# A change to a kernel

A Trainium2 kernel in raw Bass. Each change is traced through the code before it is run; then its result is given, and at the end why.

## The inputs

From the reference program:

~~~python
D_MODEL = 1024
BATCH = 1
SEQ = 256
DEPTH = 2
N_MIXERS = 2
N_A_LAYERS = (DEPTH + 1) // 2
N_B_LAYERS = DEPTH // 2
RMS_EPS = 1e-6
NEG_INF = -1e30
A_GROUPS = ((128, 1), (512, 4), (2048, 16))
A_N_GROUPS = len(A_GROUPS)
A_HEADS = 16
A_HEAD_DIM = D_MODEL // A_HEADS
A_WIDTH = A_HEADS * A_HEAD_DIM
A_IN_WIDTH = A_N_GROUPS * 3 * A_WIDTH
ROPE_THETA = 10000.0
B_HEADS = 4
B_KEY_DIM = D_MODEL // 2 // B_HEADS
B_VAL_DIM = D_MODEL // B_HEADS
B_QK_WIDTH = B_HEADS * B_KEY_DIM
B_V_WIDTH = B_HEADS * B_VAL_DIM
B_GATE_RANK = 16
B_GATE_TAU = 16.0
B_CHUNK = 64
B_IN_WIDTH = 2 * B_QK_WIDTH + 2 * B_V_WIDTH + 2 * B_GATE_RANK
FFN_HIDDEN = -(-8 * D_MODEL // (3 * 256)) * 256
DEPTH_2 = 1
CTX_LEN = 256
GRID_W = 64
ATTN_HEADS = 8
ATTN_KV_HEADS = 2
ATTN_GROUP = ATTN_HEADS // ATTN_KV_HEADS
HEAD_DIM = 128
ROPE_AXIS_DIM = HEAD_DIM // 2
Q_BLOCK = 128
GDN_HEADS = 8
GDN_DK = 128
GDN_DV = 128
GDN_CHUNK = 64
SHORT_CONV = 3
D_FF = 2816
FFN_CONV = 3
NORM_EPS = 1e-6
def setup_inputs(seed=0):
    out = dict(first_inputs(seed))
    for name, value in second_inputs(seed + 1).items():
        if name != "x":
            out[name + "_2"] = value
    return out
def setup_inputs(seed=0):
    import zlib
    import numpy as np
    out = dict(_drawn_inputs(seed))
    spreads = {}
    factors = {'a_q_norm': 8.0,
     'a_k_norm': 8.0,
     'b_gate_bias_f': 3.76,
     'b_gate_bias_b': 3.673,
     'b_out_norm': 15.504,
     'ctx_2': 19.087,
     'c_ctx_2': 10.196,
     'b_mod_2': 4.142,
     'q_norm_w_2': 200.0,
     'k_norm_w_2': 200.0,
     'a_log_2': 3.342,
     'gdn_norm_w_2': 41.039,
     'ffn_conv_b_2': 34.761}
    for name, (base, spread) in spreads.items():
        noise = np.random.default_rng([zlib.crc32(name.encode()), seed]).standard_normal(out[name].shape)
        drawn = base * np.exp(spread * noise) if base else spread * noise
        out[name] = jnp.asarray(drawn.astype(out[name].dtype))
    for name, factor in factors.items():
        out[name] = (out[name] * factor).astype(out[name].dtype)
    return out
~~~

## The kernel

This version passes the check below. Parts that the changes do not touch are left out, as marked.

~~~python
from contextlib import contextmanager
import concourse.bass as bass
from concourse import mybir
import numpy as np
F32 = mybir.dt.float32
F32R = mybir.dt.float32r
I32 = mybir.dt.int32
ALU = mybir.AluOpType
ACT = mybir.ActivationFunctionType
AX = mybir.AxisListType
P = 128
D = 1024
KT = D // P
SEQ = 256
TT = SEQ // P
EPS = 1e-6
CW = 512
HK = 4
A_GROUPS = ((128, 1), (512, 4), (2048, 16))
NG = len(A_GROUPS)
A_HEADS, A_HD = 16, 64
GLA_HEADS, GLA_DK, GLA_DV, GLA_RANK, GLA_TAU = 4, 128, 256, 16, 16.0
CHUNK = 64
NCH = SEQ // CHUNK
FF = 2816
FT = FF // P
N_FFC = FF // 256
NH2, KV2, HD2 = 8, 2, 128
GROUP2 = NH2 // KV2
GDN_HEADS, GDN_D = 8, 128
NT2 = 4
NK = 10
LEVELS = (1, 2, 4, 8, 16, 32)
GDN_PER = dict(pe=80, act=43, dve=50, pool=7)
# ... lines 35 to 67 left out
def attention_masks():
    i, j = np.arange(SEQ)[:, None], np.arange(SEQ)[None, :]
    m = [np.where((abs(i - j) <= w // 2) & ((i - j) % d == 0), 0, -1e30) for w, d in A_GROUPS]
    m = np.stack(m, 1).astype(np.float32)
    return np.ascontiguousarray(m.reshape(TT, P, NG, SEQ).transpose(1, 0, 2, 3)).reshape(P, -1)
class Counter:
    def __init__(self, nc, name):
        self.sem, self.name, self.n = nc.alloc_semaphore(name), name, 0
        self.var, self.per, self.top = None, 0, 0
    def inc(self, ins, by=1):
        ins.then_inc(self.sem, by)
        self.n += by
        return (self, self.n, self.var is not None)
    def now(self):
        return (self, self.n, self.var is not None)
    def back(self, k):
        return (self, max(self.n - k, 0), self.var is not None)
def w(eng, *marks):
    best = {}
    for m in marks:
        if m is not None and (m[0] not in best or best[m[0]][1] <= m[1]):
            best[m[0]] = m
    for c, v, moving in best.values():
        if moving and c.var is not None and c.per:
            eng.wait_ge(c.sem, c.var * c.per + v)
        elif v > 0:
            eng.wait_ge(c.sem, v)
def bc(ap, axis, n):
    ap = ap.unsqueeze(axis)
    shape = list(ap.shape)
    shape[axis] = n
    return ap.to_broadcast(shape)
def build(nc, ins, out, const_at, vec_at, row_at, stop=None):
    pe, act, dve, pool, sp = nc.tensor, nc.scalar, nc.vector, nc.gpsimd, nc.sync
    T, A, V, G = (Counter(nc, "s_" + n) for n in ("pe", "act", "dve", "pool"))
# ... lines 103 to 106 left out
    L = Counter(nc, "s_small")
    stored = Counter(nc, "s_stored")
    counters = [T, A, V, G, *raw_in, *hi_ok, *lo_ok, *used]
    def w_apart(eng, *marks):
        w(eng, *marks)
        if eng is dve:
            dve.memset(unused[:, 0:1], 0.0)
        elif eng is act:
            act.activation(unused[:, 3:4], unused[:, 1:2], ACT.Copy)
        else:
            pool.tensor_tensor(unused[:, 2:3], unused[:, 1:2], unused[:, 1:2], ALU.add)
    @contextmanager
    def loop(n, chunks, **per):
        names = dict(pe=T, act=A, dve=V, pool=G)
        each = {c: 0 for c in counters}
        each.update({names[k]: v for k, v in per.items()})
        each.update({c: chunks for c in (*hi_ok, *lo_ok, *used)})
        each.update({c: 32 * chunks for c in raw_in})
        with nc.Fori(0, n) as i:
            for c in counters:
                c.var, c.per, c.top = i, each[c], c.n
            yield i
            made = {c.name: (c.n - c.top, c.per) for c in counters}
            assert all(a == b for a, b in made.values()), f"increments per iteration: {made}"
            for c in counters:
                c.n, c.var = c.top + n * c.per, None
    at = [nc.sbuf_base + (-nc.sbuf_base) % 64]
    def place(name, shape, dt=F32, offset=None):
        n = int(np.prod(shape[1:]))
        t = nc.alloc_sbuf_tensor_at(name, shape, dt, offset=at[0] if offset is None else offset)
        if offset is None:
            at[0] += 4 * n
        return t
    ps = nc.alloc_psum_tensor("ps", [P, 8, 512], F32)
# ... lines 141 to 155 left out
    XS = 4 * KT * SEQ
# ... lines 157 to 159 left out
        def __init__(self, start=0, end=arena_n):
            self.at, self.end = start, end
        def __call__(self, *shape):
            n = int(np.prod(shape))
            v = wide[:, XS + self.at:XS + self.at + n]
            self.at += n
            assert self.at <= self.end, (self.at, self.end)
            names = "abcdef"[:len(shape)]
            if len(shape) > 1:
                v = v.rearrange(f"p ({' '.join(names)}) -> p {' '.join(names)}", **dict(zip(names, shape)))
            return v
    def const(name):
        a, b = const_at[name]
        return cst[:, a:b]
    def vcol(name):
        a, b = vec_at[name]
        return vec[:, a:b]
    def load_row(dst, name):
        a, b = row_at[name]
        L.inc(act.dma_start(dst, ins["rows"][a:b].partition_broadcast(P)), 16)
    ident = const("ident")
    def xh(k, t0, t1, seq=0):
        return xs[:, 2 * seq, k, t0:t1]
    def xl(k, t0, t1, seq=0):
        return xs[:, 2 * seq + 1, k, t0:t1]
    def request(source):
        if source is None:
            return
        for s in range(2):
# ... lines 189 to 195 left out
            lo_ok[s].inc(dve.tensor_tensor(wlo[:, s, 0:nk, :], raw[:, s, 0:nk, :],
                                           whi[:, s, 0:nk, :].bitcast(F32), ALU.subtract))
    def cols(wmat, c0, k0=0, nks=(HK, HK)):
        def source(s):
            nk, kk = nks[s], k0 + (nks[0] if s else 0)
            h = nk // 2
            return [((j * h, (j + 1) * h, 0, CW),
                     wmat[(kk + j * h) * P:(kk + (j + 1) * h) * P, bass.ds(c0, CW)].rearrange("(k p) n -> p k n", p=P))
                    for j in range(2)], nk
        return source
    def gate_up(wmat, c):
        def source(s):
            return [((0, HK, 256 * j, 256 * (j + 1)),
                     wmat[s * HK * P:(s + 1) * HK * P, bass.ds(c * 256 + j * FF, 256)].rearrange("(k p) n -> p k n", p=P))
                    for j in range(2)], HK
        return source
    def mm3(o, ahi, alo, bhi, blo, start, stop):
        pe.matmul(o, ahi, bhi, start=start, stop=False)
        pe.matmul(o, ahi, blo, start=False, stop=False)
        return pe.matmul(o, alo, bhi, start=False, stop=stop)
    def chunk_tok(banks, tiles=(0, 1), width=CW):
        for s in range(2):
            w(pe, hi_ok[s].now(), lo_ok[s].now())
            for b, t in zip(banks, tiles):
                for k in range(HK):
                    kk, t0 = s * HK + k, (t % 2) * P
                    i_ = mm3(ps[:, b, 0:width], xh(kk, t0, t0 + P, t // 2), xl(kk, t0, t0 + P, t // 2),
                             whi[:, s, k, 0:width], wlo[:, s, k, 0:width],
                             s == 0 and k == 0, s == 1 and k == HK - 1)
            m = used[s].inc(i_)
        return m
    def chunk_feat(banks, both=False):
        n = 2 * SEQ if both else SEQ
        for s in range(2):
            w(pe, hi_ok[s].now(), lo_ok[s].now())
            for mb, b in enumerate(banks):
                for k in range(HK):
                    kk = s * HK + k
                    if both:
                        rh, rl = xs[:, 0:4:2, kk, :], xs[:, 1:4:2, kk, :]
                    else:
                        rh, rl = xs[:, 0, kk, :], xs[:, 1, kk, :]
                    i_ = mm3(ps[:, b, 0:n], whi[:, s, k, mb * P:(mb + 1) * P],
                             wlo[:, s, k, mb * P:(mb + 1) * P], rh, rl,
                             s == 0 and k == 0, s == 1 and k == HK - 1)
            m = used[s].inc(i_)
        return m
    def settle(*engs):
        for e in engs or (pe, act, dve, pool):
            w(e, T.now(), A.now(), V.now(), G.now(), used[0].now(), used[1].now())
    def rsqrt(dst, src):
        w(dve, A.inc(act.activation(dst, src, ACT.Sqrt, bias=eps_col)))
        return V.inc(dve.reciprocal(dst, dst))
    def rstd_of(src, n, width, st, sq):
        for j in range(n):
            w(act, A.now())
            A.inc(act.activation(sq, src[:, j, :], ACT.Square, scale=width ** -0.5, accum_out=st[:, j:j + 1]))
        w(act, A.now())
        rsqrt(st[:, 0:n], st[:, 0:n])
    def to_split(src, seq, stage, scale=None, shift=None):
        read = [None, None]
        for g in range(KT // 2):
            b = g % 2
            w(pe, read[b])
            for j in range(2):
                for t in range(TT):
                    i_ = pe.transpose(ps[:, b, (j * 2 + t) * P:(j * 2 + t + 1) * P], src(t, 2 * g + j), ident)
            m = T.inc(i_)
            view = ps[:, b, :].rearrange("p (k n) -> p k n", k=2)
            stv = stage[:, b, :].rearrange("p (k n) -> p k n", k=2)
            w(dve, m, V.now())
            if scale is None:
                V.inc(dve.tensor_copy(stv, view))
            else:
                V.inc(dve.tensor_tensor(stv, view, bc(scale[:, 2 * g:2 * g + 2], 2, SEQ), ALU.mult))
            read[b] = V.now()
            if shift is not None:
                w(dve, V.now())
                V.inc(dve.tensor_tensor(stv, stv, bc(shift[:, 2 * g:2 * g + 2], 2, SEQ), ALU.add))
            w(act, V.now())
            hs = xs[:, 2 * seq, 2 * g:2 * g + 2, :]
            A.inc(act.activation(hs, stv, ACT.Copy))
            w(dve, A.now())
            V.inc(dve.tensor_tensor(xs[:, 2 * seq + 1, 2 * g:2 * g + 2, :], stv, hs.bitcast(F32), ALU.subtract))
        w(pe, A.now(), V.now())
    def norm_split(src, seq, c, scale, shift=None):
        st, sq, xn, stage = c(8), c(D), c(TT, D), c(2, 512)
        settle()
        rstd_of(src, TT, D, st, sq)
        w(dve, V.now())
        for t in range(TT):
            V.inc(dve.tensor_scalar(xn[:, t, :], src[:, t, :], st[:, t:t + 1], None, ALU.mult))
        w(pe, V.now())
        to_split(lambda t, k: xn[:, t, k * P:(k + 1) * P], seq, stage, scale, shift)
    def add_product(wmat, nxt, gate=None, tmp=None):
        for n in range(2):
            m = chunk_tok((2 * n, 2 * n + 1))
            request(cols(wmat, CW) if n == 0 else nxt)
            o = resid[:, :, n * CW:(n + 1) * CW]
            w(dve, m, V.now())
            if gate is None:
                V.inc(dve.tensor_tensor(o, o, ps[:, 2 * n:2 * n + 2, :], ALU.add))
            else:
                V.inc(dve.tensor_tensor(tmp, ps[:, 2 * n:2 * n + 2, :], bc(gate[:, n * CW:(n + 1) * CW], 1, TT), ALU.mult))
                w(dve, V.now())
                V.inc(dve.tensor_tensor(o, o, tmp, ALU.add))
    def ffn(w_up, w_down, nxt, conv=None, gate=None):
        settle()
        c = Carve(end=arena_n - 2 * FT * SEQ)
        tmp, val = c(2, 2, SEQ), c(2, 2, SEQ)
        yb, zb = (c(2, 4, SEQ), c(2, 4, SEQ)) if conv is not None else (None, None)
        prod = c(TT, CW)
        nv, na, ng = (4, 3, 1) if conv is not None else (2, 2, 0)
        def one(ci, par, after):
            b0 = 4 * par
# ... lines 311 to 314 left out
            up = ps[:, b0 + 2:b0 + 4, 0:SEQ]
            if conv is None:
                w(act, m, *two_ago)
                A.inc(act.activation(tmp[:, par, :, :], ps[:, b0:b0 + 2, 0:SEQ], ACT.Silu))
            else:
                y, z = yb[:, par, :, :], zb[:, par, :, :]
                taps = ccur[:, par, :].rearrange("p (a t b) -> p a t b", a=2, t=4)
                w(pool, *two_ago)
                G.inc(pool.tensor_copy(taps, conv[:, :, :, bass.ds(ci * 2, 2)]))
                tap = [[taps[:, q // 2, t, q % 2:q % 2 + 1] for t in range(4)] for q in range(4)]
                w(act, m, G.now(), *two_ago)
                for q in range(4):
                    i_ = act.activation(y[:, q, :], ps[:, b0 + q, 0:SEQ], ACT.Identity, scale=tap[q][1], bias=tap[q][3])
                A.inc(i_)
                w(dve, A.now(), V.now())
                for q in range(4):
                    dve.scalar_tensor_tensor(z[:, q, 1:SEQ], ps[:, b0 + q, 0:SEQ - 1], tap[q][0],
                                             y[:, q, 1:SEQ], ALU.mult, ALU.add)
                V.inc(dve.tensor_copy(z[:, :, 0:1], y[:, :, 0:1]))
                w(dve, V.now())
                for q in range(4):
                    dve.scalar_tensor_tensor(y[:, q, 0:SEQ - 1], ps[:, b0 + q, 1:SEQ], tap[q][2],
                                             z[:, q, 0:SEQ - 1], ALU.mult, ALU.add)
                V.inc(dve.tensor_copy(y[:, :, SEQ - 1:SEQ], z[:, :, SEQ - 1:SEQ]))
                w(act, V.now())
# ... lines 340 to 343 left out
            w(act, V.now())
            hs = hid[:, 0, bass.ds(ci * 2, 2), :]
            A.inc(act.activation(hs, val[:, par, :, :], ACT.Copy))
            w(dve, A.now())
            V.inc(dve.tensor_tensor(hid[:, 1, bass.ds(ci * 2, 2), :], val[:, par, :, :], hs.bitcast(F32), ALU.subtract))
        with loop((N_FFC - 1) // 2, 2, dve=2 * nv, act=2 * na, pool=2 * ng) as i:
            one(i * 2, 0, gate_up(w_up, i * 2 + 1))
            one(i * 2 + 1, 1, gate_up(w_up, i * 2 + 2))
# ... lines 352 to 354 left out
        for n in range(2):
            for j, (k0, nks) in enumerate(splits):
                for s in range(2):
                    w(pe, hi_ok[s].now(), lo_ok[s].now())
                    for t in range(TT):
                        for k in range(nks[s]):
                            kk = k0 + s * HK + k
                            i_ = mm3(ps[:, 2 * n + t, :], hid[:, 0, kk, t * P:(t + 1) * P],
                                     hid[:, 1, kk, t * P:(t + 1) * P], whi[:, s, k, :], wlo[:, s, k, :],
# ... lines 364 to 371 left out
            w(dve, m, V.now())
            if gate is not None:
                V.inc(dve.tensor_tensor(prod, pv, bc(gate[:, n * CW:(n + 1) * CW], 1, TT), ALU.mult))
                w(dve, V.now())
                pv = prod
            V.inc(dve.tensor_tensor(o, o, pv, ALU.add))
    def head_norm_rope(x, nh, hd, nt, cos, sin, dst, bufs, rope=True):
        sq, r, xn, a, b = bufs
        n = nt * nh
        g = sq[:, 0:n * hd]
        w(act, V.now(), G.now())
        A.inc(act.activation(g.rearrange("p (t m) -> p t m", t=nt), x, ACT.Square, scale=hd ** -0.5))
        w(dve, A.now())
        V.inc(dve.tensor_reduce(r[:, 0:n], g.rearrange("p (n d) -> p n d", d=hd), AX.X, ALU.add))
        w(act, V.now())
        rsqrt(r[:, 0:n], r[:, 0:n])
# ... lines 388 to 394 left out
        av, bv = (q[:, 0:n * hd].rearrange("p (t h d) -> p t h d", t=nt, d=hd) for q in (a, b))
        w_apart(pool, V.now())
        for t in range(nt):
            i_ = pool.tensor_tensor(av[:, t], xv[:, t], bc(cos[:, t, :], 1, nh), ALU.mult)
# ... lines 399 to 407 left out
        V.inc(i_)
        w_apart(pool, V.now(), G.now())
        for t in range(nt):
            i_ = pool.tensor_tensor(dst(t), av[:, t], bv[:, t], ALU.add)
        G.inc(i_)
        return done_psum
    def layer_a(nxt):
        w_in, w_out = ins["a_w_in"][0], ins["a_w_out"][0]
        c = Carve()
        q_k = c(2, NG, TT, D)
        vv = c(NG, TT, D)
        keep = c.at
        tabs = c(2, NG, 2, TT, A_HD)
        gains = c(2, NG, A_HD)
        sq = c(1024)
        bufs = (sq, c(16), c(1024), c(1024), sq)
        load_row(gains.rearrange("p a b c -> p (a b c)"), "a_gains")
        w(pool, L.now())
        cosv = const("cos_a").rearrange("p (t d) -> p t d", t=TT)
        sinv = const("sin_a").rearrange("p (t d) -> p t d", t=TT)
        for j in range(2):
            for g in range(NG):
                for t in range(TT):
                    G.inc(pool.tensor_tensor(tabs[:, 0, g, j, t, :], cosv[:, t, :], gains[:, j, g, :], ALU.mult))
                    for s_ in range(2):
                        o, i_ = slice(s_ * 32, s_ * 32 + 32), slice(32 - s_ * 32, 64 - s_ * 32)
                        G.inc(pool.tensor_tensor(tabs[:, 1, g, j, t, o], sinv[:, t, o], gains[:, j, g, i_], ALU.mult))
        w(dve, G.now())
        def chunk(g, j, nxt_, ends):
            kind, half, gi = j // 2, j % 2, bass.ds(g, 1)
            b0 = 2 * (j % 4)
            w(pe, *ends[max(j - 1, 0)])
            m = chunk_tok((b0, b0 + 1))
            request(nxt_)
            w(act, m)
            w(dve, m)
            x = ps[:, b0:b0 + 2, :]
            flat = "p a t d -> p (a t) d"
            if kind < 2:
                head_norm_rope(
                    x, 8, A_HD, TT, tabs[:, 0, gi, kind, :, :].rearrange(flat), tabs[:, 1, gi, kind, :, :].rearrange(flat),
                    lambda t: q_k[:, kind, gi, t, half * CW:(half + 1) * CW].rearrange("p a (h d) -> p (a h) d", d=A_HD),
                    bufs)
            else:
                A.inc(act.activation(vv[:, gi, :, half * CW:(half + 1) * CW].rearrange(flat), x, ACT.Copy))
            ends.append((V.now(), A.now()))
        with loop(NG - 1, 6, act=2 * 4 + 2, dve=4 * 4, pool=2 * 4) as g:
            ends = [(V.now(), A.now())]
            for j in range(6):
                chunk(g, j, cols(w_in, g * (3 * D) + (j + 1) * CW), ends)
        ends = [(V.now(), A.now())]
        for j in range(6):
            chunk(NG - 1, j, cols(w_in, (NG - 1) * 3 * D + (j + 1) * CW) if j < 5 else cols(w_out, 0), ends)
        c = Carve(-XS, -XS // 2)
        stg, kT = c(2, 6, P), c(6, P)
        qz = [c(6, P) for _ in range(2)]
        o = Carve(-XS // 2, 0)(TT, D)
        c = Carve(start=keep)
        S, E, ET = (c(2, NG * SEQ) for _ in range(3))
        mask = c(TT, NG * SEQ)
        mx, ngm, l, rl = (c(4) for _ in range(4))
        settle()
        w(act, V.now())
        L.inc(act.dma_start(mask.rearrange("p a b -> p (a b)"), ins["a_mask"]), 16)
        w(dve, L.now())
        for h in range(2):
            V.inc(dve.memset(qz[h][64 - 64 * h:128 - 64 * h, :, :], 0.0))
        scale = A_HD ** -0.5
        with loop(A_HEADS // 2, 0, pe=1 + 3 * 4, act=2 + 2 * 4, dve=1 + 5 * 4, pool=0) as hp:
            pair = bass.ds(hp * P, P)
            w(act, T.now())
            for kind in range(2):
                for g in range(NG):
                    i_ = act.activation(stg[:, kind, 2 * g:2 * g + 2, :], q_k[:, kind, g, :, pair], ACT.Copy)
            A.inc(i_)
            w(pe, A.now(), V.now())
            for kind in range(2):
                for j in range(6):
                    b = 2 * kind + j // 4
                    i_ = pe.transpose(ps[:, b, (j % 4) * P:(j % 4 + 1) * P], stg[:, kind, j, :], ident)
            tm = T.inc(i_)
            pq = ps[:, 0:2, :].rearrange("p a b -> p (a b)")
            pk = ps[:, 2:4, :].rearrange("p a b -> p (a b)")
            w(act, tm)
            A.inc(act.activation(kT.rearrange("p a b -> p (a b)"), pk[:, 0:768], ACT.Copy))
            w(dve, tm)
            for h in range(2):
                r = slice(64 * h, 64 * h + 64)
                i_ = dve.tensor_copy(qz[h][r].rearrange("p a b -> p (a b)"), pq[r, 0:768])
            V.inc(i_)
            w(pe, A.now(), V.now())
            state = {}
            def scores(u):
                h, t, par = u // 2, u % 2, u % 2
                b = 4 + 2 * par
                if u >= 2:
                    w(pe, state[u - 2]["out"])
                for g in range(NG):
                    i_ = pe.matmul(ps[:, b + g // 2, (g % 2) * SEQ:(g % 2 + 1) * SEQ], qz[h][:, 2 * g + t, :],
                                   kT[:, 2 * g:2 * g + 2, :], start=True, stop=True)
                w_apart(dve, T.inc(i_), A.now())
                sc = ps[:, b:b + 2, :].rearrange("p a b -> p (a b)")[:, 0:NG * SEQ]
                V.inc(dve.tensor_tensor_reduce(out=S[:, par, :], in0=sc, in1=mask[:, t, :], scale=1.0, scalar=-3e38,
                                               op0=ALU.add, op1=ALU.max, accum_out=mx[:, u:u + 1]))
                w(dve, V.now())
                V.inc(dve.tensor_scalar(ngm[:, u:u + 1], mx[:, u:u + 1], -scale, None, ALU.mult))
                w(act, V.now(), T.now())
                A.inc(act.activation(E[:, par, :], S[:, par, :], ACT.Exp, bias=ngm[:, u:u + 1], scale=scale,
                                     accum_out=l[:, u:u + 1]))
                state[u] = {"exp": A.now()}
            def values(u):
                h, t, par = u // 2, u % 2, u % 2
                b = 2 * par
                w(pe, state[u]["exp"])
                for j in range(6):
                    i_ = pe.transpose(ps[:, b + j // 4, (j % 4) * P:(j % 4 + 1) * P], E[:, par, j * P:(j + 1) * P], ident)
                tm = T.inc(i_)
                w(act, tm)
                A.inc(act.activation(ET[:, par, 0:512], ps[:, b, :], ACT.Copy))
                w(dve, tm, state[u]["exp"])
                V.inc(dve.tensor_copy(ET[:, par, 512:768], ps[:, b + 1, 0:256]))
                V.inc(dve.reciprocal(rl[:, u:u + 1], l[:, u:u + 1]))
                w(pe, A.now(), V.now())
                po = ps[:, 5 + 2 * par, 256:384]
                for j in range(6):
                    i_ = pe.matmul(po, ET[:, par, j * P:(j + 1) * P], vv[:, j // 2, j % 2, pair], start=(j == 0), stop=(j == 5))
                w(dve, T.inc(i_), V.now())
                state[u]["out"] = V.inc(dve.tensor_scalar(
                    o[:, t, bass.ds(hp * P + 64 * h, 64)], po[:, 64 * h:64 * h + 64], rl[:, u:u + 1], None, ALU.mult))
            for u in range(4):
                scores(u)
                if u:
                    values(u - 1)
            values(3)
        c = Carve()
        stage = c(2, 512)
        settle()
        to_split(lambda t, k: o[:, t, k * P:(k + 1) * P], 0, stage)
        add_product(w_out, nxt)
    def layer_b(nxt):
        w_in, w_out = ins["b_w_in"][0], ins["b_w_out"][0]
        QK, VW = GLA_HEADS * GLA_DK, GLA_HEADS * GLA_DV
        settle()
        c = Carve()
        qT, kT_ = c(GLA_HEADS, SEQ), c(GLA_HEADS, SEQ)
        v, r = c(TT, VW), c(TT, VW)
        la = c(2, GLA_HEADS * SEQ)
        wz = c(KT, 2 * GLA_RANK)
        z, zT = c(TT, 2 * GLA_RANK), c(2, SEQ)
        wg = c(2, QK)
        gain = c(VW)
        t1, t2 = c(2, GLA_HEADS * SEQ), c(2, GLA_HEADS * SEQ)
        w(act, V.now(), T.now(), G.now())
        L.inc(act.dma_start(wz, w_in[:, 2 * QK + 2 * VW:].rearrange("(k p) n -> p k n", p=P)), 16)
        L.inc(act.dma_start(wg[0:GLA_RANK, 0, :], ins["b_w_gate_f"][0]), 16)
        L.inc(act.dma_start(wg[0:GLA_RANK, 1, :], ins["b_w_gate_b"][0]), 16)
        load_row(gain, "b_out_norm")
        m = chunk_feat(range(0, 4))
        request(cols(w_in, CW))
        w(act, m)
        A.inc(act.activation(qT, ps[:, 0:4, 0:SEQ], ACT.Copy, scale=GLA_DK ** -0.5))
        m = chunk_feat(range(4, 8))
        request(cols(w_in, 2 * CW))
        w(act, m)
        A.inc(act.activation(kT_, ps[:, 4:8, 0:SEQ], ACT.Copy))
        for j in range(4):
            dst = (v, r)[j // 2]
            b0 = 2 * j
            w(pe, A.now())
            m = chunk_tok((b0, b0 + 1))
            request(cols(w_in, (3 + j) * CW) if j < 3 else cols(w_out, 0))
            w(act, m)
            o_ = dst[:, :, (j % 2) * CW:(j % 2 + 1) * CW]
            A.inc(act.activation(o_, ps[:, b0:b0 + 2, :], ACT.Copy if j < 2 else ACT.Silu))
        w(pe, L.now(), A.now(), V.now())
        for t in range(TT):
            for k in range(KT):
                pe.matmul(ps[:, t, 0:32], xs[:, 0, k, t * P:(t + 1) * P].bitcast(F32), wz[:, k, :], start=(k == 0), stop=False)
                i_ = pe.matmul(ps[:, t, 0:32], xs[:, 1, k, t * P:(t + 1) * P].bitcast(F32), wz[:, k, :], start=False, stop=(k == KT - 1))
        w(dve, T.inc(i_))
        V.inc(dve.tensor_copy(z, ps[:, 0:2, 0:32]))
        w(pe, V.now())
        for d in range(2):
            for t in range(TT):
                i_ = pe.transpose(ps[0:GLA_RANK, 2 + d, t * P:(t + 1) * P], z[:, t, 16 * d:16 * d + 16], ident)
        w(dve, T.inc(i_))
        V.inc(dve.tensor_copy(zT[0:GLA_RANK, :, :], ps[0:GLA_RANK, 2:4, 0:SEQ]))
        w(pe, V.now())
        for d in range(2):
            for h in range(GLA_HEADS):
                i_ = pe.matmul(ps[:, 4 + 2 * d + h // 2, (h % 2) * SEQ:(h % 2 + 1) * SEQ],
                               wg[0:GLA_RANK, d, h * P:(h + 1) * P], zT[0:GLA_RANK, d, :], start=True, stop=True)
        w(dve, T.inc(i_))
        bias = vcol("gla_bias").rearrange("p (d h) -> p d h", d=2)
        for d in range(2):
            i_ = dve.tensor_tensor(t1[:, d].rearrange("p (h n) -> p h n", h=4),
                                   ps[:, 4 + 2 * d:6 + 2 * d, :].rearrange("p b (h n) -> p (b h) n", h=2),
                                   bc(bias[:, d, :], 2, SEQ), ALU.add)
        w(act, V.inc(i_))
        A.inc(act.activation(t2, t1, ACT.Abs))
        w(act, A.now())
        A.inc(act.activation(t2, t2, ACT.Exp, scale=-1.0))
        w(act, A.now())
        A.inc(act.activation(t2, t2, ACT.Ln, bias=1.0))
        w(dve, A.now(), V.now())
        V.inc(dve.tensor_scalar(t1, t1, 0.0, 1.0 / GLA_TAU, ALU.min, ALU.mult))
        w(dve, V.now())
        V.inc(dve.scalar_tensor_tensor(la, t2, -1.0 / GLA_TAU, t1, ALU.mult, ALU.add))
        keepm = t1[:, 0, :]
        w(dve, V.now())
# ... lines 618 to 620 left out
        w(dve, V.now())
        V.inc(dve.tensor_tensor_scan(t2[:, 0, :], keepm, la[:, 0, :], 0.0, ALU.mult, ALU.add))
        V.inc(dve.tensor_tensor_scan(t2[:, 1, ::-1], keepm, la[:, 1, ::-1], 0.0, ALU.mult, ALU.add))
        w(dve, V.now())
        NB = GLA_HEADS * NCH
# ... lines 626 to 629 left out
        e34 = e3.rearrange("p d (n c) -> p d n c", c=CHUNK)
        last = [b4[:, 0, :, CHUNK - 1], b4[:, 1, :, 0]]
        for d in range(2):
            i_ = dve.tensor_tensor(e34[:, d], bc(last[d], 2, CHUNK), b4[:, d], ALU.subtract)
        V.inc(i_)
        w(act, V.now())
        for d in range(2):
            act.activation(dec[:, d, :], last[d], ACT.Exp)
        act.activation(e1, t2, ACT.Exp)
        act.activation(e2, t2, ACT.Exp, scale=-1.0)
        A.inc(act.activation(e3, e3, ACT.Exp))
        o = c(TT, VW)
        qd, kd, ke = c(2, SEQ), c(2, SEQ), c(2, SEQ)
        kt = [c(2, TT, P) for _ in range(2)]
        AT = c(TT, P)
        S = c(2, NCH, GLA_DV)
# ... lines 646 to 650 left out
        mf, mb = const("gla_f").bitcast(I32), const("gla_b").bitcast(I32)
        with loop(GLA_HEADS, 0, pe=4 + TT, act=1, dve=2 + 2 + 2 * (NCH - 1) + TT) as h:
            hs = bass.ds(h * SEQ, SEQ)
            hv = bass.ds(h * GLA_DV, GLA_DV)
            w(dve, T.now(), A.now(), V.now())
            for d in range(2):
                e = [x[:, d, hs] for x in (e1, e2, e3)]
                qh, kh = (x[:, bass.ds(h, 1), :].rearrange("p a n -> p (a n)") for x in (qT, kT_))
                dve.tensor_tensor(qd[:, d, :], qh, e[0], ALU.mult)
                dve.tensor_tensor(kd[:, d, :], kh, e[1], ALU.mult)
# ... lines 661 to 663 left out
            for d in range(2):
                for t in range(TT):
                    i_ = pe.transpose(ps[:, 0, (2 * d + t) * P:(2 * d + t + 1) * P], ke[:, d, t * P:(t + 1) * P], ident)
            w(act, T.inc(i_))
            for q in range(2):
                rr = slice(64 * q, 64 * q + 64)
                i_ = act.activation(kt[q][rr].rearrange("p a b c -> p (a b c)"), ps[rr, 0, :], ACT.Copy)
            A.inc(i_)
            for d in range(2):
                for t in range(TT):
                    i_ = pe.matmul(ps[:, 1, (2 * d + t) * P:(2 * d + t + 1) * P], kd[:, d, t * P:(t + 1) * P],
                                   qd[:, d, t * P:(t + 1) * P], start=True, stop=True)
            m = T.inc(i_)
            for d, mk in ((0, mf), (1, mb)):
                w_apart(dve, m, V.now())
                for t in range(TT):
                    i_ = dve.copy_predicated(AT[:, t, :], mk, ps[:, 1, (2 * d + t) * P:(2 * d + t + 1) * P])
                V.inc(i_)
            w(pe, A.now())
            kv = {}
            for d in range(2):
                for j in range(NCH - 1):
                    n = j if d == 0 else NCH - 1 - j
                    slot = ps[:, 2 + d * 2 + j // 2, (j % 2) * SEQ:(j % 2 + 1) * SEQ]
                    kv[d, j] = slot
                    i_ = pe.matmul(slot, kt[n % 2][:, d, n // 2, :], v[:, n // 2, hv], start=True, stop=True)
                w(dve, T.inc(i_))
                for j in range(NCH - 1):
# ... lines 692 to 695 left out
                    else:
                        w(dve, V.now())
                        i_ = dve.scalar_tensor_tensor(S[:, d, to, :], S[:, d, n, :], dec[:, d, bass.ds(h * NCH + n, 1)],
                                                      kv[d, j], ALU.mult, ALU.add)
                    V.inc(i_)
            w(pe, V.now())
            for t in range(TT):
                po = ps[:, 6 + t, 0:GLA_DV]
                pe.matmul(po, AT[:, t, :], v[:, t, hv], start=True, stop=False)
                for q in range(2):
                    n = 2 * t + q
                    rows, cs = slice(64 * q, 64 * q + 64), slice(n * CHUNK, (n + 1) * CHUNK)
                    dirs = [d for d in range(2) if not (d == 0 and n == 0) and not (d == 1 and n == NCH - 1)]
                    for d in dirs:
                        i_ = pe.matmul(ps[rows, 6 + t, 0:GLA_DV], qd[:, d, cs], S[:, d, n, :], start=False,
                                       stop=(d == dirs[-1]))
                w(dve, T.inc(i_))
                V.inc(dve.tensor_copy(o[:, t, hv], po))
        settle(act, dve, pe)
        sq, st = e1.rearrange("p a b -> p (a b)"), dec.rearrange("p a b -> p (a b)")
        A.inc(act.activation(sq, o.rearrange("p a b -> p (a b)"), ACT.Square, scale=GLA_DV ** -0.5))
        w(dve, A.now())
        nh = TT * GLA_HEADS
        V.inc(dve.tensor_reduce(st[:, 0:nh], sq.rearrange("p (n d) -> p n d", d=GLA_DV), AX.X, ALU.add))
        w(act, V.now())
        w(dve, rsqrt(st[:, 0:nh], st[:, 0:nh]), L.now())
# ... lines 722 to 730 left out
    def modulation(nxt):
        w_mod = ins["w_mod_2"][0]
        settle()
        c = Carve()
        bias, sil, wide_c, rows = c(6, D), c(2, KT), c(KT, SEQ), c(2, CW)
        load_row(bias.rearrange("p a b -> p (a b)"), "b_mod")
        w(act, V.now())
        act.activation(sil[:, 0, :], vcol("c"), ACT.Silu)
# ... lines 739 to 742 left out
        w(act, V.now())
        A.inc(act.activation(xs[:, 0, :, :], wide_c, ACT.Copy))
        w(dve, A.now(), L.now())
        V.inc(dve.tensor_tensor(xs[:, 1, :, :], wide_c, xs[:, 0, :, :].bitcast(F32), ALU.subtract))
        w(pe, V.now())
        ends = [None, None]
        for j in range(12):
# ... lines 750 to 753 left out
            request(cols(w_mod, (j + 1) * CW) if j < 11 else nxt)
            brow = bias[:, which, n * CW:(n + 1) * CW]
            w(dve, m, V.now(), T.now())
            if which % 3 == 2:
                V.inc(dve.tensor_tensor(grow[:, which // 3, n * CW:(n + 1) * CW], ps[:, b, :], brow, ALU.add))
                ends[b] = V.now()
                continue
            V.inc(dve.tensor_tensor(rows[:, b, :], ps[:, b, :], brow, ALU.add))
            ends[b] = V.now()
            w(pe, V.now())
            for q in range(4):
                i_ = pe.transpose(ps[:, 2 + b, q * P:(q + 1) * P], rows[:, b, q * P:(q + 1) * P], ident)
            w(dve, T.inc(i_))
            v_ = (0, 1, None, 2, 3)[which]
            colv = ps[:, 2 + b, :].rearrange("p (q n) -> p q n", q=4)[:, :, 0:P:64]
            V.inc(dve.tensor_scalar(modcol[:, v_, 4 * n:4 * n + 4, :], colv, 1.0 if v_ % 2 else 0.0, None, ALU.add))
            ends[b] = V.now()
    def attention_2(akv_next, o):
        w_in = ins["w_in_2"][0]
        QW = 3616
        c = Carve(end=arena_n - 2048)
        k, v, q = c(NT2, KV2 * HD2), c(NT2, KV2 * HD2), c(TT, NH2 * HD2)
        tk, tq = c(2, NT2, HD2), c(2, TT, HD2)
        gk, gq = c(HD2), c(HD2)
        sq = c(1024)
        bufs = (sq, c(16), c(1024), c(1024), sq)
        kT = c(KV2, NT2 * P)
        settle(act)
        load_row(gk, "k_norm")
# ... lines 783 to 819 left out
        stg, qT = c(TT, CW), c(TT, CW)
        E, ET = c(2, CW), c(2, CW)
        mx, ngm, l, rl = (c(8) for _ in range(4))
        assert c.at <= NT2 * 512 + 2048 + 1536 + 256 + 1024 * 3 + 16
        settle(act, dve)
        scale = HD2 ** -0.5
        with loop(KV2, 0, pe=1 + 8 * 3, act=1 + 8 * 1, dve=1 + 8 * 5) as g:
# ... lines 827 to 835 left out
            state = {}
            def scores(u):
                h, t, par = u // 2, u % 2, u % 2
                w(pe, V.now() if u < 2 else state[u - 2]["exp"])
                i_ = pe.matmul(ps[:, 2 + par, :], qT[:, t, h * P:(h + 1) * P],
                               kT[:, bass.ds(g, 1), :].rearrange("p a n -> p (a n)"), start=True, stop=True)
                w(dve, T.inc(i_), A.now())
                V.inc(dve.tensor_reduce(mx[:, u:u + 1], ps[:, 2 + par, :], AX.X, ALU.max))
                w(dve, V.now())
                V.inc(dve.tensor_scalar(ngm[:, u:u + 1], mx[:, u:u + 1], -scale, None, ALU.mult))
                w(act, V.now(), T.now())
                state[u] = {"exp": A.inc(act.activation(E[:, par, :], ps[:, 2 + par, :], ACT.Exp, bias=ngm[:, u:u + 1],
                                                        scale=scale, accum_out=l[:, u:u + 1]))}
            def values(u):
                h, t, par = u // 2, u % 2, u % 2
                w(pe, state[u]["exp"], V.now() if u < 2 else state[u - 2]["out"])
                for j in range(NT2):
                    i_ = pe.transpose(ps[:, 4 + par, j * P:(j + 1) * P], E[:, par, j * P:(j + 1) * P], ident)
                w(dve, T.inc(i_), state[u]["exp"], V.now())
                V.inc(dve.tensor_copy(ET[:, par, :], ps[:, 4 + par, :]))
                m_ = V.now()
                V.inc(dve.reciprocal(rl[:, u:u + 1], l[:, u:u + 1]))
                w(pe, m_)
                for j in range(NT2):
                    i_ = pe.matmul(ps[:, 6 + par, 0:P], ET[:, par, j * P:(j + 1) * P], v[:, j, bass.ds(g * HD2, HD2)],
                                   start=(j == 0), stop=(j == NT2 - 1))
                w(dve, T.inc(i_), V.now())
                state[u]["out"] = V.inc(dve.tensor_scalar(o[:, t, bass.ds(g * CW + h * P, P)], ps[:, 6 + par, 0:P],
                                                          rl[:, u:u + 1], None, ALU.mult))
# ... lines 865 to 869 left out
    def gdn_inputs(qkv, nxt):
# ... lines 871 to 899 left out
        with loop(2, 2, act=4, dve=4, pool=2) as i:
# ... lines 901 to 903 left out
        for ci in (4, 5):
            one(ci, ci % 2, cols(w_in, c0 + (ci + 1) * CW) if ci == 4 else nxt, (V.back(2), A.back(2)))
    def gdn_scalars(qkv, sc, c):
        wz, zf = c(KT, 32), c(512)
        a_log, dt = c(16), c(16)
# ... lines 909 to 923 left out
        read = T.now()
# ... lines 925 to 934 left out
        A.inc(act.activation(rn, lens, ACT.Sqrt, bias=eps_col))
# ... lines 936 to 950 left out
        A.inc(act.activation(t2, t2, ACT.Exp, scale=-1.0))
        act.activation(a_log, a_log, ACT.Exp)
        w(act, A.now())
        A.inc(act.activation(t2, t2, ACT.Ln, bias=1.0))
# ... lines 955 to 984 left out
    def gdn_heads(qkv, sc, o, lo, hi):
        NM = NT2 * 2
        hn = lo(NK, NT2 * 2)
        PTn, NTm, XT, X, Y = lo(2, TT, P), lo(2, NT2, P), lo(2, NT2, P), lo(2, NT2, P), lo(2, NT2, P)
        BT = [lo(2, NT2, P) for _ in range(2)]
# ... lines 990 to 992 left out
        R, PT, PD, S, qst, dl = hi(2, NT2, P), hi(2, TT, P), hi(TT, P), hi(2, 4, P), hi(SEQ), lo(2, NT2, P)
# ... lines 994 to 1013 left out
        def block(h, j):
            return qkv[:, bass.ds(h + 8 * j, 1) if not isinstance(h, int) else slice(h + 8 * j, h + 8 * j + 1), :].rearrange("p a n -> p (a n)")
        def column(h):
            c_ = bass.ds(h, 1) if not isinstance(h, int) else slice(h, h + 1)
            return sc.rearrange("p k t d h -> p k (t d) h")[:, :, :, c_].rearrange("p k n a -> p k (n a)")
        def prepare(h, ready):
            w(dve, *ready["hn free"])
            v0 = V.inc(dve.tensor_copy(hn, column(h)))
# ... lines 1022 to 1081 left out
            bt_ok = {}
            def level_part(j, free):
                w(pool, mn, free)
                bt_ok[j] = G.inc(pool.tensor_tensor(BT[(j - 1) % 2], NTm, lev0_bc(lev[j]), ALU.mult))
# ... lines 1086 to 1126 left out
            ready["banks free"] = xt_ok[1]
        def operands(h, ready):
            w_apart(act, ready["out"])
            act.activation(kst, block(h, 1), ACT.Copy)
# ... lines 1131 to 1150 left out
        def state_at(d, n):
            return S[:, d, n, :] if n < 4 else Sc[:, d, n - 4, :]
        def recur(h, ready):
            s_ok = [ready["R"]] * 2
            r_ok = [ready["R"]] * 2
# ... lines 1156 to 1224 left out
        def braid(a, b):
            a, b = iter(a), iter(b)
            while any([next(x, "end") is None for x in (a, b)]):
                pass
        def after(first, second):
            yield from first
            yield from second
        def done():
            return {"hn free": (V.now(), A.now(), G.now()), "BT free": T.now(), "banks free": V.now(), "rec": V.now(),
                    "out": V.now(), "mn": V.now(), "R": V.now(), "XTr": V.now()}
        ready = done()
        for _ in after(prepare(0, ready), operands(0, ready)):
# ... lines 1237 to 1240 left out
        for _ in recur(GDN_HEADS - 1, done()):
            pass
        settle(sp)
    def lev0_bc(m):
        return bc(bc(m, 1, NT2), 1, 2)
# ... lines 1246 to 1264 left out
        sc = c(NK, NT2, 2, GDN_HEADS)
        gdn_scalars(qkv, sc, Carve(start=c.at, end=arena_n - 2048))
# ... lines 1267 to 1307 left out
        after = [cols(ins["w_pa_2"][0], CW), cols(ins["w_pd_2"][0], 0), cols(ins["w_pd_2"][0], CW), cols(ins["w_out_2"][0], 0)]
# ... lines 1309 to 1336 left out
    f_norm = vcol("ffn_norm").rearrange("p (l k) -> p l k", k=KT)
    def finish(src):
        settle(sp)
        stored.inc(sp.dma_start(out[0].rearrange("(t p) d -> p t d", p=P), src), 16)
        w(sp, stored.now())
# ... lines 1342 to 1359 left out
    last = cols(ins["w_down_2"][0], 0)
# ... lines 1361 to 1371 left out
def pack(parts):
    at, n = {}, 0
    for name, a in parts:
        at[name] = (n, n + a.shape[-1])
        n += a.shape[-1]
    return np.ascontiguousarray(np.concatenate([a for _, a in parts], -1)), at
def by_partition(v):
    a = np.asarray(v)
    a = a.reshape(-1, a.shape[-1] // P, P)
    return np.ascontiguousarray(a.reshape(-1, P).T)
_WEIGHTS = ["x", "a_w_in", "a_w_out", "b_w_in", "b_w_gate_f", "b_w_gate_b", "b_w_out", "ffn_w_gate_up",
            "ffn_w_down", "ctx_2", "w_mod_2", "w_in_2", "w_pa_2", "w_pd_2", "w_out_2", "w_up_2", "w_down_2"]
def kernel(**inputs):
# ... lines 1385 to 1401 left out
    arrays.update(consts=consts, vecs=vecs, rows=rows, a_mask=attention_masks())
    nc = bacc.Bacc("TRN2", target_bir_lowering=False, num_devices=1)
    ins = {n: nc.dram_tensor(f"in_{n}", a.shape, F32, kind="ExternalInput").ap() for n, a in arrays.items()}
    out = nc.dram_tensor("out", (1, SEQ, D), F32, kind="ExternalOutput").ap()
# ... lines 1406 to 1410 left out
~~~

## The check

Each version is built for the chip and then run in the instruction-level simulator with its race detector on. The run must end, and the outputs must be finite and agree with the reference within bounds. A version can fail by a data race, a semaphore race, a deadlock, NaN or inf, wrong values, a read of memory that it has not written, or a refusal by the build. The simulator fills memory that was never written with NaN and refuses most reads of bytes that still belong to an earlier tile. The race detector takes semaphore waits and drains, with what follows from them, as order. Queue order serves between TensorE's matmuls and transposes, except in the row-tile case below; on another engine it does not order a compute instruction's write after an earlier compute instruction's read, whatever the distance. It also counts as data races, when nothing orders them, two engines on one PSUM bank and 32-partition quadrant, reads included; two matmuls from different row tiles of one tiling mode into one bank and quadrant; and two Pool instructions in which different Q7 cores both read or both write the same 16 partitions, the cores being counted from each operand's start partition. A wait on an engine's compute instruction covers its earlier compute instructions. Most reads of SBUF or PSUM bytes last written under another tensor's name are refused, padding included.

## Change 1, to the kernel above

~~~diff
--- before.py
+++ after.py
@@ -458,87 +458,136 @@
         ends = [(V.now(), A.now())]
         for j in range(6):
             chunk(NG - 1, j, cols(w_in, (NG - 1) * 3 * D + (j + 1) * CW) if j < 5 else cols(w_out, 0), ends)
-        c = Carve(-XS, -XS // 2)
-        stg, kT = c(2, 6, P), c(6, P)
-        qz = [c(6, P) for _ in range(2)]
-        o = Carve(-XS // 2, 0)(TT, D)
+        o = Carve(-TT * D, 0)(TT, D)
+        c = Carve(-XS, -TT * D)
+        stg = c(2, 6, P)
+        kT = [c(6, P) for _ in range(2)]
+        qz = [[c(6, P) for _ in range(2)] for _ in range(2)]
         c = Carve(start=keep)
         S, E, ET = (c(2, NG * SEQ) for _ in range(3))
         mask = c(TT, NG * SEQ)
-        mx, ngm, l, rl = (c(4) for _ in range(4))
+        U = 8
+        mx, ngm, l, rl = (c(U) for _ in range(4))
         settle()
         w(act, V.now())
         L.inc(act.dma_start(mask.rearrange("p a b -> p (a b)"), ins["a_mask"]), 16)
         w(dve, L.now())
-        for h in range(2):
-            V.inc(dve.memset(qz[h][64 - 64 * h:128 - 64 * h, :, :], 0.0))
+        for z_ in qz:
+            for h in range(2):
+                V.inc(dve.memset(z_[h][64 - 64 * h:128 - 64 * h, :, :], 0.0))
         scale = A_HD ** -0.5
-        with loop(A_HEADS // 2, 0, pe=1 + 3 * 4, act=2 + 2 * 4, dve=1 + 5 * 4, pool=0) as hp:
-            pair = bass.ds(hp * P, P)
-            w(act, T.now())
+        def columns(hp, off, n):
+            return bass.ds(hp * P + off, n) if not isinstance(hp, int) else slice(hp * P + off, hp * P + off + n)
+        def stage_pair(hp, *free):
+            w_apart(pool, *free)
             for kind in range(2):
                 for g in range(NG):
-                    i_ = act.activation(stg[:, kind, 2 * g:2 * g + 2, :], q_k[:, kind, g, :, pair], ACT.Copy)
-            A.inc(i_)
-            w(pe, A.now(), V.now())
-            for kind in range(2):
-                for j in range(6):
-                    b = 2 * kind + j // 4
-                    i_ = pe.transpose(ps[:, b, (j % 4) * P:(j % 4 + 1) * P], stg[:, kind, j, :], ident)
-            tm = T.inc(i_)
-            pq = ps[:, 0:2, :].rearrange("p a b -> p (a b)")
-            pk = ps[:, 2:4, :].rearrange("p a b -> p (a b)")
-            w(act, tm)
-            A.inc(act.activation(kT.rearrange("p a b -> p (a b)"), pk[:, 0:768], ACT.Copy))
-            w(dve, tm)
+                    i_ = pool.tensor_copy(stg[:, kind, 2 * g:2 * g + 2, :], q_k[:, kind, g, :, columns(hp, 0, P)])
+            return G.inc(i_)
+        def transposed(kind, par, b, staged, *free):
+            w(pe, staged, *free)
+            for j in range(6):
+                i_ = pe.transpose(ps[:, b + j // 4, (j % 4) * P:(j % 4 + 1) * P], stg[:, kind, j, :], ident)
+            src = ps[:, b:b + 2, :].rearrange("p a b -> p (a b)")
+            m = T.inc(i_)
+            if kind:
+                w(act, m)
+                return A.inc(act.activation(kT[par].rearrange("p a b -> p (a b)"), src[:, 0:768], ACT.Copy))
+            w(dve, m)
             for h in range(2):
                 r = slice(64 * h, 64 * h + 64)
-                i_ = dve.tensor_copy(qz[h][r].rearrange("p a b -> p (a b)"), pq[r, 0:768])
-            V.inc(i_)
-            w(pe, A.now(), V.now())
-            state = {}
-            def scores(u):
-                h, t, par = u // 2, u % 2, u % 2
+                i_ = dve.tensor_copy(qz[par][h][r].rearrange("p a b -> p (a b)"), src[r, 0:768])
+            return V.inc(i_)
+        def two_pairs(i, ready, last):
+            ex, read, out, et = {0: ready["exp"]}, {0: ready["read"]}, {-2: ready["out"], -1: ready["out"]}, {}
+            pair_ok, staged = {0: None, 1: None}, ready["staged"]
+            bank_ok = {0: None, 1: None}
+            def scores(u, after_pair=()):
+                pr, h, t, par = u // 4 % 2, u // 2 % 2, u % 2, u % 2
                 b = 4 + 2 * par
-                if u >= 2:
-                    w(pe, state[u - 2]["out"])
+                w(pe, read.get(u - 2), ready["out"] if u < 2 else None, *after_pair)
                 for g in range(NG):
-                    i_ = pe.matmul(ps[:, b + g // 2, (g % 2) * SEQ:(g % 2 + 1) * SEQ], qz[h][:, 2 * g + t, :],
-                                   kT[:, 2 * g:2 * g + 2, :], start=True, stop=True)
-                w_apart(dve, T.inc(i_), A.now())
+                    i_ = pe.matmul(ps[:, b + g // 2, (g % 2) * SEQ:(g % 2 + 1) * SEQ], qz[pr][h][:, 2 * g + t, :],
+                                   kT[pr][:, 2 * g:2 * g + 2, :], start=True, stop=True)
+                w_apart(dve, T.inc(i_), ex.get(u - 2, ready["exp"]))
+                n = u % U
                 sc = ps[:, b:b + 2, :].rearrange("p a b -> p (a b)")[:, 0:NG * SEQ]
-                V.inc(dve.tensor_tensor_reduce(out=S[:, par, :], in0=sc, in1=mask[:, t, :], scale=1.0, scalar=-3e38,
-                                               op0=ALU.add, op1=ALU.max, accum_out=mx[:, u:u + 1]))
-                w(dve, V.now())
-                V.inc(dve.tensor_scalar(ngm[:, u:u + 1], mx[:, u:u + 1], -scale, None, ALU.mult))
-                w(act, V.now(), T.now())
-                A.inc(act.activation(E[:, par, :], S[:, par, :], ACT.Exp, bias=ngm[:, u:u + 1], scale=scale,
-                                     accum_out=l[:, u:u + 1]))
-                state[u] = {"exp": A.now()}
-            def values(u):
-                h, t, par = u // 2, u % 2, u % 2
+                read[u] = V.inc(dve.tensor_tensor_reduce(out=S[:, par, :], in0=sc, in1=mask[:, t, :], scale=1.0, scalar=-3e38,
+                                                         op0=ALU.add, op1=ALU.max, accum_out=mx[:, n:n + 1]))
+                w(dve, read[u])
+                return V.inc(dve.tensor_scalar(ngm[:, n:n + 1], mx[:, n:n + 1], -scale, None, ALU.mult))
+            def exponentials(u, m):
+                par, n = u % 2, u % U
+                w(act, m, T.now())
+                ex[u] = A.inc(act.activation(E[:, par, :], S[:, par, :], ACT.Exp, bias=ngm[:, n:n + 1], scale=scale,
+                                             accum_out=l[:, n:n + 1]))
+            def transposes(u):
+                par, n = u % 2, u % U
                 b = 2 * par
-                w(pe, state[u]["exp"])
+                w(pe, ex[u], out[u - 2], bank_ok[par])
                 for j in range(6):
                     i_ = pe.transpose(ps[:, b + j // 4, (j % 4) * P:(j % 4 + 1) * P], E[:, par, j * P:(j + 1) * P], ident)
                 tm = T.inc(i_)
                 w(act, tm)
-                A.inc(act.activation(ET[:, par, 0:512], ps[:, b, :], ACT.Copy))
-                w(dve, tm, state[u]["exp"])
-                V.inc(dve.tensor_copy(ET[:, par, 512:768], ps[:, b + 1, 0:256]))
-                V.inc(dve.reciprocal(rl[:, u:u + 1], l[:, u:u + 1]))
-                w(pe, A.now(), V.now())
-                po = ps[:, 5 + 2 * par, 256:384]
+                ma = A.inc(act.activation(ET[:, par, 0:512], ps[:, b, :], ACT.Copy))
+                w(dve, tm, ex[u])
+                mv = V.inc(dve.tensor_copy(ET[:, par, 512:768], ps[:, b + 1, 0:256]))
+                et[u] = (ma, mv, V.inc(dve.reciprocal(rl[:, n:n + 1], l[:, n:n + 1])))
+            def values(u):
+                pr, h, t, par = u // 4, u // 2 % 2, u % 2, u % 2
+                w(pe, *et[u][:2])
+                po = ps[:, 2 * par + 1, 256:384]
                 for j in range(6):
-                    i_ = pe.matmul(po, ET[:, par, j * P:(j + 1) * P], vv[:, j // 2, j % 2, pair], start=(j == 0), stop=(j == 5))
-                w(dve, T.inc(i_), V.now())
-                state[u]["out"] = V.inc(dve.tensor_scalar(
-                    o[:, t, bass.ds(hp * P + 64 * h, 64)], po[:, 64 * h:64 * h + 64], rl[:, u:u + 1], None, ALU.mult))
-            for u in range(4):
-                scores(u)
+                    i_ = pe.matmul(po, ET[:, par, j * P:(j + 1) * P], vv[:, j // 2, j % 2, columns(i * 2 + pr, 0, P)],
+                                   start=(j == 0), stop=(j == 5))
+                w(dve, T.inc(i_), et[u][2])
+                out[u] = V.inc(dve.tensor_scalar(o[:, t, columns(i * 2 + pr, 64 * h, 64)], po[:, 64 * h:64 * h + 64],
+                                                 rl[:, u:u + 1], None, ALU.mult))
+            for u in range(U):
+                m = None
+                if u + 1 < U or not last:
+                    after_pair = (pair_ok[1], ready.get("k1")) if u + 1 == 4 else (pair_ok[0], ready.get("k0")) if u + 1 == U else ()
+                    m = scores(u + 1, after_pair)
+                transposes(u)
+                if m is not None:
+                    exponentials(u + 1, m)
                 if u:
                     values(u - 1)
-            values(3)
+                if u in (1, 2) or (u in (5, 6) and not last):
+                    kind, par_ = 0 if u in (1, 5) else 1, 1 if u < 4 else 0
+                    b = 2 * ((u - 1) % 2)
+                    ok = transposed(kind, par_, b, staged, out[u - 1])
+                    bank_ok[(u - 1) % 2] = ok
+                    if kind == 0:
+                        pair_ok[par_] = ok
+                    else:
+                        ready[f"k{par_}"] = ok
+                        if par_ == 1 and not last:
+                            staged = stage_pair(i * 2 + 2, T.now())
+                        elif par_ == 0:
+                            staged = stage_pair(i * 2 + 3, T.now())
+            values(U - 1)
+        m = stage_pair(0, V.now())
+        mq = transposed(0, 0, 0, m, V.now())
+        mk = transposed(1, 0, 2, m)
+        m = stage_pair(1, T.now())
+        for g in range(NG):
+            w(pe, mq, mk)
+            i_ = pe.matmul(ps[:, 4 + g // 2, (g % 2) * SEQ:(g % 2 + 1) * SEQ], qz[0][0][:, 2 * g, :],
+                           kT[0][:, 2 * g:2 * g + 2, :], start=True, stop=True)
+        w_apart(dve, T.inc(i_))
+        V.inc(dve.tensor_tensor_reduce(out=S[:, 0, :], in0=ps[:, 4:6, :].rearrange("p a b -> p (a b)")[:, 0:NG * SEQ],
+                                       in1=mask[:, 0, :], scale=1.0, scalar=-3e38, op0=ALU.add, op1=ALU.max,
+                                       accum_out=mx[:, 0:1]))
+        w(dve, V.now())
+        V.inc(dve.tensor_scalar(ngm[:, 0:1], mx[:, 0:1], -scale, None, ALU.mult))
+        w(act, V.now())
+        A.inc(act.activation(E[:, 0, :], S[:, 0, :], ACT.Exp, bias=ngm[:, 0:1], scale=scale, accum_out=l[:, 0:1]))
+        def before():
+            return {"exp": A.now(), "read": V.now(), "out": V.now(), "staged": G.now()}
+        with loop(A_HEADS // 4 - 1, 0, pe=3 * U + 4, act=2 * U + 2, dve=5 * U + 2, pool=2) as i:
+            two_pairs(i, before(), False)
+        two_pairs(A_HEADS // 4 - 1, before(), True)
         c = Carve()
         stage = c(2, 512)
         settle()
~~~

### Trace

1. The diff, in order.
 - `o` moves to the last 2048 words of the xs region. `stg`, two `kT` and four `qz` fill the 6144 words below it.
 - `mx, ngm, l, rl` grow from 4 to `U = 8` words each, and all four `qz` get memsets.
 - `columns` is new: a slice or `bass.ds`.
 - `stage_pair` copies `q_k` into `stg` on Pool, counted by G.
 - `transposed` takes banks 0-1 (q, read by DVE) or 2-3 (k, read by Act).
 - `two_pairs` runs 8 units. Scores use banks 4-5 or 6-7, transposes 0-1 or 2-3, and values columns 256:384 of bank 1 or 3.
 - A prologue handles unit 0; then `Fori` runs 3 trips and one Python call with `last=True` follows.

2. Space in the xs region. XS = 4*8*256 = 8192. `Carve(-XS, -TT*D)` spans -8192 to -2048, which is 6144 words. Use is 1536 (`stg`) + 2*768 (`kT`) + 4*768 (`qz`) = 6144, so the assert holds exactly. `o` takes 2*1024 = 2048 and ends at 0. Later `to_split` with seq 0 writes words 0-4095 of xs, while `o` starts at word 6144, so its source is not overwritten.

3. Space in the arena. After `keep`, the old use is 4608 + 1536 + 16 words and the new one is 16 words more. The definition of `arena_n` is left out; growth is 64 bytes and the total cannot be formed.

4. Loop counts for one trip, against `pe=28, act=18, dve=42, pool=2`.
 - T: scores(1..8) 8, transposes 8, values 8, `transposed` at u=1,2,5,6 4; total 28.
 - A: exponentials 8, ET copies 8, k copies 2; total 18.
 - V: scores 16, ET copy and reciprocal 16, outputs 8, q copies 2; total 42.
 - G: staging at u=2 and u=6; total 2.
 The asserts hold. `before()` is called inside the loop, so its marks move with `c.var * c.per + v`; after the loop they are absolute at top + 3*per.

5. Which pair is staged where? The prologue stages pair 0, transposes it into index 0, then stages pair 1. Trip i=0 consumes pair 1 at u=1,2, stages pair 2 at u=2, consumes it at u=5,6 and stages pair 3. Trip i=2 ends by staging pair 7. The last call, i=3, consumes pair 7 and stages nothing. Values use `i * 2 + pr`, covering pairs 0 to 7, both heads and both `t`, so all of `o` is written.

6. Can Pool overwrite `stg` while PE reads it? `stage_pair(..., T.now())` follows the k transposes, and T covers the earlier q transposes. PE in turn waits `staged`: at u=1 `ready["staged"]` is the previous trip's u=6 copy, at u=5 the copy of u=2. Pool reads `q_k` after `settle()` in the prologue, and nothing writes `q_k` again. `w_apart` rewrites `unused[:, 2:3]` on Pool, but T passed after PE waited on the previous staging's G, which covers the earlier write. `tensor_copy` on Pool touches only SBUF, all partitions from 0, so each Q7 core stays on its own 16.

7. Prologue. `transposed(0, 0, 0, m, V.now())` comes after the memsets of `qz`, and PE is settled, so banks 0-3 are free. The k half goes to 2-3. Unit 0 waits `mq, mk` before banks 4-5. `mask` is covered by the earlier `w(dve, L.now())`. DVE waits T, Act waits V, and E[:, 0] and l[0] are filled before the first trip reads them.

8. Score banks. scores(2) writes 4-5 after `read.get(0)`, which is `ready["read"]`, past the reduce of unit 0. scores(1) has no read[-1], but `ready["out"]` is V.now() and covers the last read of 6-7. scores(8) waits read[6], `pair_ok[0]` and `k0`. Each pair of banks is rewritten only after its DVE read.

9. Banks 0-3, first steps.
 - u=0: transposes(0) waits ex[0] and out[-2]. Act reads bank 0, DVE bank 1.
 - u=1: transposes(1) writes 2-3; PE had waited `mk`, or in later trips et[7] of the previous trip. values(0) waits et[0] before bank 1. `transposed` q then waits out[0] and writes 0-1; DVE reads them and sets bank_ok[0].
 - u=2: transposes(2) waits bank_ok[0] and out[0]. values(1) uses bank 3. `transposed` k waits out[1], Act reads 2-3 and sets bank_ok[1].
 - u=3: transposes(3) waits bank_ok[1]. values(2) waits et[2] for bank 1.
 The Trainium skill's PSUM page has two engines on one bank and quadrant collide, reads included. Here Act on bank 0 and DVE on bank 1 are apart, and every change of owner has a wait.

10. Banks 0-3, later steps. u=5 puts q in 0-1 after out[4], u=6 puts k in 2-3 after out[5]; transposes(6) and (7) wait bank_ok[0] and [1]. At the trip's edge values(7) uses bank 3; the next transposes(1) waits out[-1] = V.now(), and Act's read of bank 2 was waited by PE through et[7].

11. Do the new `qz` and `kT` get overwritten early? `qz[0]` is rewritten at u=5, its last reader being scores(3), issued at u=2; DVE waits on a later T. `kT[0]` follows at u=6 likewise. `qz[1]` is rewritten at u=1 after scores(7) of the previous trip. scores(4) waits `pair_ok[1]` and `k1`, both set by u=2.

12. S, E, ET and the columns.
 - S[:, par] rewrite waits ex[u-2] on DVE, through the `ex.get` default for u=1.
 - E rewrite in exponentials waits T.now(), past transposes(u-1) for the old contents.
 - ET[:, par] rewrite follows tm, and PE had waited out[u-2], which follows the matmuls reading it.
 - l[0] is rewritten by Act at u=7 after V of scores(8), later than the reciprocal in transposes(0).
 - rl[n] is rewritten by DVE after tm, which covers the output of the previous trip, so its same-engine write after read is ordered.
 - ngm[n] and mx[n] return after eight units, with ex and `read` waits in between.
 - `values` waits et[u][2] for `rl`; the old `V.now()` covered no more.

13. Deadlock? PE issues scores(u+1), transposes(u), values(u-1), then `transposed`. Each wait names an instruction emitted earlier on another queue. Act's copy for transposes(u) precedes exponentials(u+1), whose V mark needs scores(u+1), already before it on PE. Pool's staging needs T marks already emitted. No cycle appears. In the last call u=7 gives m None, and `exponentials` is skipped.

14. Weighing. No fault was found. The riskiest new access is the pair transposes sharing banks 0-3 with the value work; `w(pe, ex[u], out[u-2], bank_ok[par])` and `w(pe, staged, *free)` with out[u-1] close it. The 64 bytes against an unseen `arena_n` remain a small doubt. The forecast is a pass.

Verdict before the run: it passes the check (chance of passing: 86 in 100).

### Result

The version passed the check.

## Why change 1 passed

A near version failed with a data race:

~~~text
RaceCondition: Single-core race (core 0)
WRITE(xs_59) without proper synchronization with prior op READ(wide_61) which is PE instruction #1461, but this WRITE is only synchronized with PE instructions through #1460.
Prior Instruction I-3071 :  PE Matmult out=[dt.float32@ps_set+512:[[4096, 128], [1, 128]]] in=[dt.float32@cst_53_set:[[2944, 128], [1, 128]], dt.float32@wide_61_set+256:[[33472, 128], [1, 128]]] start_tensor_calc=True stop_tensor_calc=True is_transpose=True tile_size=(128, 128) tile_position=(0, 0) 
[cut]
~~~

From that version to this one:

~~~diff
--- before.py
+++ after.py
@@ -459,6 +459,6 @@
         for j in range(6):
             chunk(NG - 1, j, cols(w_in, (NG - 1) * 3 * D + (j + 1) * CW) if j < 5 else cols(w_out, 0), ends)
-        c = Carve(-XS, 0)
-        o = c(TT, D)
+        o = Carve(-TT * D, 0)(TT, D)
+        c = Carve(-XS, -TT * D)
         stg = c(2, 6, P)
         kT = [c(6, P) for _ in range(2)]
@@ -555,6 +555,5 @@
                     values(u - 1)
                 if u in (1, 2) or (u in (5, 6) and not last):
-                    kind, par_ = (u + 1) % 2 if u < 4 else (u + 1) % 2, 1 if u < 4 else 0
-                    kind = 0 if u in (1, 5) else 1
+                    kind, par_ = 0 if u in (1, 5) else 1, 1 if u < 4 else 0
                     b = 2 * ((u - 1) % 2)
                     ok = transposed(kind, par_, b, staged, out[u - 1])
~~~

The easiest place to break is the reuse of the xs region by the output `o`. After the loop, `to_split(lambda t, k: o[:, t, k * P:(k + 1) * P], 0, stage)` has PE read `o` group by group while Act and DVE write xs at seq 0, words 0 to 4095. `o = Carve(-TT * D, 0)(TT, D)` puts `o` at words 6144 to 8191, clear of those writes.

The near version took `o` first from `c = Carve(-XS, 0)`, so `o` began at word 0. The message's PE transpose reads `wide_61_set+256` into `ps_set+512`. That is bank 1, with t=0, k=2, hence g=1. The unordered write to `xs_59` is likely Act's `hs` for g=0, words 0 to 511; the message does not name it. Act there waits only `V.now()`, which follows group 0's transposes, matching "only synchronized with PE instructions through #1460".

The deciding rule comes from the code and the message: nothing orders an `hs` write after later groups' reads, so source and target must be disjoint. The version before the change had the same `to_split` lines, protected by `o = Carve(-XS // 2, 0)(TT, D)`, words 4096 to 6143. `stg`, `kT` and the first 1024 words of `qz` do lie under the new writes, but their readers end before `settle()`.

On a chip. No chip run of this version is shown, and a pass in the simulator leaves that open.

The trace in hindsight. The forecast was right. Step 2 decided it: `o` "starts at word 6144", beyond the words 0 to 4095 that `to_split` writes, which is exactly what the near version lacked. Steps 4 to 13 close the bank and staging risks by quoted waits and the counter risk by counts. Recounting gives 28, 18, 42 and 2 increments per trip and 6144 words in the carve. Step 13 is too broad where it says that each wait names an instruction "on another queue": `w(dve, read[u])` and the wait on `et[u][2]` make DVE wait on its own earlier instructions, which leaves the absence of a cycle standing. Step 14 ranked the shared banks 0-3 as riskiest; the near run shows the placement of `o` was at least as easy to break. Step 3 rested on the left-out `arena_n`; the build's acceptance settles that doubt.

To carry over. When a change repacks scratch buffers into a region that a later step rewrites piecewise while reading its source, compute the word ranges of source and writes and require them to be disjoint, unless a wait covers every later read.
